# A change to a kernel

A Trainium2 kernel in raw Bass. Each change is traced through the code before it is run; then its result is given, and at the end why.

## The inputs

From the reference program:

~~~python
D_MODEL = 1024
BATCH = 1
SEQ = 128
DEPTH = 1
DEC_BATCH = 1
DEC_SEQ = 2048
PAST_LEN = 128
GRID_W = 64
MIX_W = D_MODEL
ATT_W = MIX_W // 2
RET_W = MIX_W - ATT_W
HEAD_DIM = 64
N_Q_HEADS = ATT_W // HEAD_DIM
N_KV_HEADS = 2
Q_PER_KV = N_Q_HEADS // N_KV_HEADS
KV_W = N_KV_HEADS * HEAD_DIM
N_RET_HEADS = 4
RET_DV = RET_W // N_RET_HEADS
RET_DK = RET_DV // 2
RET_QK_W = N_RET_HEADS * RET_DK
ROPE_THETA = 10000.0
Q_BLOCK = 128
RET_CHUNK = 128
N_EXPERTS = 16
EXPERT_FF = 1024
CAPACITY_FACTOR = 2
EPS = 1e-6
IN_COLS = ATT_W + 2 * KV_W + 2 * RET_QK_W + 2 * RET_W
SPLIT_POINTS = (ATT_W, ATT_W + KV_W, ATT_W + 2 * KV_W, ATT_W + 2 * KV_W + RET_QK_W,
                ATT_W + 2 * KV_W + 2 * RET_QK_W, ATT_W + 2 * KV_W + 2 * RET_QK_W + RET_W)
kernel_name = 'hymba_dit_retention_ec_step'
_drawn_inputs = setup_inputs
def setup_inputs(seed: int = 0) -> dict:
    key = jax.random.key(seed)
    ks = jax.random.split(key, 24)
    f32 = jnp.float32
    def nrm(k, shape, scale):
        return jax.random.normal(k, shape, f32) * scale
    base_decay = np.log(-np.log(1.0 - 2.0 ** (-5.0 - np.arange(N_RET_HEADS)))).astype(np.float32)
    return {
        'x_prompt': nrm(ks[0], (BATCH, SEQ, D_MODEL), 1.0),
        'x_sample': nrm(ks[1], (DEC_BATCH, DEC_SEQ, D_MODEL), 1.0),
        'cache_attn_k': nrm(ks[2], (DEC_BATCH, DEPTH, PAST_LEN, N_KV_HEADS, HEAD_DIM), 1.0),
        'cache_attn_v': nrm(ks[3], (DEC_BATCH, DEPTH, PAST_LEN, N_KV_HEADS, HEAD_DIM), 1.0),
        'state_ret': nrm(ks[4], (DEC_BATCH, DEPTH, 2, N_RET_HEADS, RET_DK, RET_DV), 0.5),
        'c': nrm(ks[5], (DEC_BATCH, D_MODEL), 1.0),
        'c_ctx': nrm(ks[6], (D_MODEL,), 1.0),
        'w_mod': nrm(ks[7], (DEPTH, D_MODEL, 6 * D_MODEL), D_MODEL ** -0.5),
        'b_mod': nrm(ks[8], (DEPTH, 6 * D_MODEL), 0.02),
        'norm1_w': 1.0 + nrm(ks[9], (DEPTH, D_MODEL), 0.02),
        'norm2_w': 1.0 + nrm(ks[10], (DEPTH, D_MODEL), 0.02),
        'w_in': nrm(ks[11], (DEPTH, D_MODEL, IN_COLS), D_MODEL ** -0.5),
        'q_norm_w': 1.0 + nrm(ks[12], (DEPTH, HEAD_DIM), 0.02),
        'k_norm_w': 1.0 + nrm(ks[13], (DEPTH, HEAD_DIM), 0.02),
        'ret_decay_logit': jnp.asarray(base_decay)[None, None, :] + nrm(ks[14], (DEPTH, 2, N_RET_HEADS), 0.1),
        'ret_gn_w': 1.0 + nrm(ks[15], (DEPTH, N_RET_HEADS, RET_DV), 0.02),
        'w_out': nrm(ks[16], (DEPTH, MIX_W, D_MODEL), MIX_W ** -0.5),
        'w_router': nrm(ks[17], (DEPTH, D_MODEL, N_EXPERTS), D_MODEL ** -0.5),
        'w_gate': nrm(ks[18], (DEPTH, N_EXPERTS, D_MODEL, EXPERT_FF), D_MODEL ** -0.5),
        'w_up': nrm(ks[19], (DEPTH, N_EXPERTS, D_MODEL, EXPERT_FF), D_MODEL ** -0.5),
        'w_down': nrm(ks[20], (DEPTH, N_EXPERTS, EXPERT_FF, D_MODEL), EXPERT_FF ** -0.5),
        'norm_f_w': 1.0 + nrm(ks[21], (D_MODEL,), 0.02),
    }
def setup_inputs(seed=0):
    import zlib
    import numpy as np
    out = dict(_drawn_inputs(seed))
    spreads = {}
    factors = {'cache_attn_k': 4.216,
     'cache_attn_v': 4.998,
     'state_ret': 3.215,
     'q_norm_w': 5.374,
     'k_norm_w': 8.168,
     'ret_gn_w': 12.875,
     'norm_f_w': 7.618,
     'norm2_w': 4.208}
    for name, (base, spread) in spreads.items():
        noise = np.random.default_rng([zlib.crc32(name.encode()), seed]).standard_normal(out[name].shape)
        drawn = base * np.exp(spread * noise) if base else spread * noise
        out[name] = __import__('jax').numpy.asarray(drawn.astype(out[name].dtype))
    for name, factor in factors.items():
        out[name] = (out[name] * factor).astype(out[name].dtype)
    return out
~~~

## The kernel

This version passes the check below. Parts that the changes do not touch are left out, as marked.

~~~python
from contextlib import ExitStack
import concourse.bass as bass
from concourse import mybir
P = 128
D = 1024
DC = D // P
T_LAT = 2048
NT = T_LAT // P
T_CTX = 128
NTA = NT + 1
GRID_W = 64
HD = 64
NQ = 8
NKV = 2
QPK = NQ // NKV
NH = NQ + NKV
ATT_W = NQ * HD
KV_W = NKV * HD
RH = 4
DK = 64
DV = 128
RQK = RH * DK
RET_W = RH * DV
IN_COLS = ATT_W + 2 * KV_W + 2 * RQK + 2 * RET_W
QK_W = ATT_W + KV_W
REST_W = IN_COLS - QK_W
NE = 16
FF = 1024
FC = FF // P
CAP = 2 * T_LAT // NE
CAP_CTX = 2 * T_CTX // NE
SLOTS = CAP + CAP_CTX
EPS = 1e-6
# ... lines 34 to 37 left out
I32 = mybir.dt.int32
# ... lines 39 to 48 left out
class Core:
    def __init__(self, nc, ctx):
        self.nc, self.ctx = nc, ctx
        self.own = []
    def sb(self, name, shape, dt=F32):
        return self.ctx.enter_context(self.nc.sbuf_tensor(name, shape, dt))
    def ps(self, name, shape, dt=F32):
        return self.ctx.enter_context(self.nc.psum_tensor(name, shape, dt))
    def sem(self, name):
        self.own.append(self.ctx.enter_context(self.nc.semaphore(name)))
        return self.own[-1]
    def clear(self):
        with self.nc.Block() as block:
            @block.sync
            def _(sp):
                for sem in self.own:
                    self.nc.sync.sem_clear(sem)
    def sems(self, name, n):
        return [self.sem(f"{name}_{i}") for i in range(n)]
# ... lines 68 to 71 left out
def conditioning_and_projection_weights(nc, g, w_hi, w_lo, a):
    with ExitStack() as ctx:
# ... lines 74 to 76 left out
        NB = 4
        rows = k.sb("m_rows", [NV, P])
# ... lines 79 to 81 left out
        raw = [k.sb(f"m_raw{i}", [P, IN_COLS]) for i in range(2)]
# ... lines 83 to 91 left out
        block = blocks.enter_context(nc.Block())
        @block.sync
        def _(sp):
            for n, (v, at) in enumerate([(a["b_mod"][0], 0), (a["norm1_w"][0], NORM1), (a["norm2_w"][0], NORM2),
                                         (a["c"][0], COND), (a["c_ctx"], COND + DC)]):
                m = v.shape[0] // P
                sp.dma_start(rows[at:at + m, :], v.rearrange("(k p) -> k p", p=P)).then_inc(rows_in, 16)
            for b in range(NB):
                sp.dma_start(wm[b][:, :, :], wmod_v[0, b]).then_inc(wm_in[b], 16)
            with sp.Fori(1, NG // NB) as q:
                for b in range(NB):
                    sp.wait_ge(wm_used[b], q)
                    sp.dma_start(wm[b][:, :, :], wmod_v[bass.ds(q, 1), b].rearrange("a p k n -> (a p) k n"))\
                      .then_inc(wm_in[b], 16)
        @block.gpsimd
        def _(pool):
            nc.gpsimd.memset(g["ident"][:, :], 0.0).then_inc(ident_in, 1)
            pool.wait_ge(ident_in, 1)
            nc.gpsimd.affine_select(out=g["ident"][:, :], in_=g["ident"][:, :], compare_op=ALU.not_equal, fill=1.0,
                                    base=0, pattern=[[-1, P]], channel_multiplier=1).then_inc(ident_ok, 1)
        @block.tensor
        def _(pe):
            pe.wait_ge(rows_in, 80)
            pe.wait_ge(ident_ok, 1)
            nc.tensor.transpose(ps_cols[:, :], rows[:, :], g["ident"][0:NV, 0:NV]).then_inc(cols_t, 1)
            pe.wait_ge(c_ok, 1)
            for q in range(NG // NB):
                for b in range(NB):
                    pe.wait_ge(wm_in[b], 16 * (q + 1))
                    for h in range(GC // P):
                        e = (q * NB + b) * (GC // P) + h
                        for c in range(DC):
                            mm = nc.tensor.matmul(ps_mod[:, e, :], wm[b][:, c, h * P:(h + 1) * P], cc[:, c, :],
                                                  start=(c == 0), stop=(c == DC - 1))
                    mm.then_inc(wm_used[b], 1)
        @block.scalar
        def _(act):
            def load(c):
                act.dma_start(raw[c % 2][:, :], a["w_in"][0, c * P:(c + 1) * P, :]).then_inc(raw_in[c % 2], 16)
            load(0)
            load(1)
            act.wait_ge(cols_ok, 1)
            nc.scalar.activation(ce[:, :, :], cols[:, COND:COND + 2 * DC].rearrange("p (s k) -> p k s", s=2), ACT.Exp, scale=-1.0)\
                .then_inc(ce_ok, 1)
            for c in range(DC):
                act.wait_ge(raw_in[c % 2], 16 * (c // 2 + 1))
                nc.scalar.activation(w_hi[:, c, :], raw[c % 2][:, :], ACT.Copy).then_inc(hi_ok, 1)
                if c + 2 < DC:
                    act.wait_ge(lo_ok, c + 1)
                    load(c + 2)
        @block.vector
        def _(dve):
            dve.wait_ge(cols_t, 1)
            nc.vector.tensor_copy(cols[:, :], ps_cols[:, :]).then_inc(cols_ok, 1)
            dve.wait_ge(ce_ok, 1)
            nc.vector.tensor_scalar(ce[:, :, :], ce[:, :, :], 1.0, None, ALU.add).then_inc(c_step, 1)
            dve.wait_ge(c_step, 1)
            nc.vector.reciprocal(ce[:, :, :], ce[:, :, :]).then_inc(c_step, 1)
            dve.wait_ge(c_step, 2)
            nc.vector.tensor_tensor(cc[:, :, :], ce[:, :, :], cols[:, COND:COND + 2 * DC].rearrange("p (s k) -> p k s", s=2),
                                    ALU.mult).then_inc(c_ok, 1)
            for c in range(DC):
                dve.wait_ge(hi_ok, c + 1)
                nc.vector.tensor_tensor(w_lo[:, c, :], raw[c % 2][:, :], w_hi[:, c, :].bitcast(F32), ALU.subtract)\
                    .then_inc(lo_ok, 1)
            for b in range(NB):
                dve.wait_ge(wm_used[b], NG // NB)
            nc.vector.tensor_tensor(g["mod"][:, 0:EARLY, :], ps_mod[:, :, :],
                                    cols[:, 0:EARLY].rearrange("p (e o) -> p e o", o=1).broadcast_to([P, EARLY, 2]),
                                    ALU.add).then_inc(mod_ok, 1)
            dve.wait_ge(mod_ok, 1)
            nc.vector.tensor_scalar(g["gain"][:, 0, :, :], g["mod"][:, SCALE1:SCALE1 + DC, :], 1.0, None, ALU.add).then_inc(mod_ok, 1)
            dve.wait_ge(mod_ok, 2)
            nc.vector.tensor_tensor(g["gain"][:, 0, :, :], g["gain"][:, 0, :, :],
                                    cols[:, NORM1:NORM1 + DC].rearrange("p (e o) -> p e o", o=1).broadcast_to([P, DC, 2]),
                                    ALU.mult).then_inc(mod_ok, 1)
        blocks.close()
        k.clear()
def project(nc, g, w_hi, w_lo, a, s):
    with ExitStack() as ctx:
# ... lines 172 to 174 left out
        junk = k.sb("p_junk", [P, D], BF16)
        ss, ms, rs = (k.sb(f"p_{n}", [P, 2]) for n in ("ss", "ms", "rs"))
        half = k.sb("p_half", [P, NH])
# ... lines 178 to 190 left out
        x_in, rope_in = k.sems("p_x_in", 2), k.sems("p_rope_in", 2)
        w_row_in = k.sem("p_w_row_in")
        sq, mean, rstd = k.sem("p_sq"), k.sem("p_mean"), k.sem("p_rstd")
# ... lines 194 to 206 left out
        block = blocks.enter_context(nc.Block())
# ... lines 208 to 276 left out
        def _(pe):
            def turn(h, j, i):
                pe.wait_ge(xn, i + 1)
                pe.wait_ge(modulated, i * DC)
                for c in range(DC):
                    t = nc.tensor.transpose(psT[:, c, :], x[j][:, c * P:(c + 1) * P], g["ident"][:, :])
                    if c % 4 == 3:
                        t.then_inc(turned, 1)
            def groups(h, j, i, which):
                for n in which:
                    at, w = GROUPS[n]
                    pe.wait_ge(ev[n], i)
                    if n == 0:
                        pe.wait_ge(hi_ok, i + 1)
                        pe.wait_ge(lo_ok, i + 1)
                    for c in range(DC):
                        last = three_pass(nc, psP[n][:, 0:w], h_hi[j][:, c, :], h_lo[j][:, c, :],
                                          w_hi[:, c, at:at + w], w_lo[:, c, at:at + w], c == 0, c == DC - 1)
                    last.then_inc(mm[n], 1)
            turn(0, 0, 0)
            def body(h, j, i):
                groups(h, j, i, (0, 1, 2))
                if not is_ctx(i):
                    turn(*lane(h, j, 1), i + 1)
                groups(h, j, i, (3, 4))
            over_tiles(pe, body)
        @block.scalar
        def _(act):
            def square(h, j, i):
                act.wait_ge(x_in[j], (h + 1) * 16)
                act.wait_ge(sq, i)
                act.wait_ge(mean, i)
                nc.scalar.activation(junk[:, :], x[j][:, :], ACT.Square, accum_out=ss[:, 0:1]).then_inc(sq, 1)
# ... lines 310 to 381 left out
        def _(pool):
# ... lines 383 to 389 left out
            def body(h, j, i):
# ... lines 391 to 405 left out
                if not is_ctx(i):
                    pool.wait_ge(q_w, i + 1)
                    for half_at in range(2):
                        dst = t2[:, :, :].rearrange("p h (r x f) -> p h r x f", r=2, x=2)
# ... lines 410 to 435 left out
def retention(nc, g, a, s):
    with ExitStack() as ctx:
# ... lines 438 to 449 left out
        half = k.sb("r_half", [P, RH])
# ... lines 451 to 462 left out
        junk = k.sb("r_junk", [P, DV], BF16)
# ... lines 464 to 482 left out
        y_ok, c_t, c_ok = (k.sem(f"r_{n}") for n in ("y_ok", "c_t", "c_ok"))
        c_out = k.sems("r_c_out", 2)
        blocks = ctx.enter_context(ExitStack())
        block = blocks.enter_context(nc.Block())
# ... lines 487 to 513 left out
        def _(sp):
# ... lines 515 to 555 left out
            def store(h, off):
                sp.wait_ge(c_ok, 2 * h + off + 1)
                sp.dma_start(rows_of(s["ct"], h, off)[:, 4 * P:], cT[off % 2][:, :, :].rearrange("p c t -> p (c t)"))\
                  .then_inc(c_out[off % 2], 16)
# ... lines 560 to 609 left out
        def _(act):
# ... lines 611 to 633 left out
            def body(h, off):
# ... lines 635 to 638 left out
                for hh in range(RH):
                    if hh > 0 or not known(h, off, 0):
                        act.wait_ge(oss_ok, i * RH + hh)
                    nc.scalar.activation(junk[:, :], ps_o[off % 2][:, hh, :], ACT.Square,
                                         accum_out=oss[:, hh:hh + 1]).then_inc(oss_ok, 1)
# ... lines 644 to 841 left out
KEY_TILES = NT + 1
# ... lines 843 to 855 left out
def attention(nc, g, a, s):
    with ExitStack() as ctx:
# ... lines 858 to 875 left out
        sums, total_s, rsum = k.sb("a_sums", [P, 2, 3]), k.sb("a_total", [P, 2]), k.sb("a_rsum", [P, NQ])
# ... lines 877 to 881 left out
        ps_t = [k.ps(f"a_ps_t{i}", [P, 4, P]) for i in range(2)]
# ... lines 883 to 898 left out
        block = blocks.enter_context(nc.Block())
# ... lines 900 to 966 left out
        def _(sp):
# ... lines 968 to 1002 left out
            def store(t):
                dst = s["ct"][t] if isinstance(t, int) else s["ct"][bass.ds(t, 1)].rearrange("a p n -> (a p) n")
                sp.dma_start(dst[:, 0:4 * P], attT[:, :, :].rearrange("p c t -> p (c t)")).then_inc(att_out, 16)
# ... lines 1006 to 1008 left out
        def _(pool):
            nc.gpsimd.memset(fold[:, :], 0.0).then_inc(fold_ok, 1)
            for half_at in range(2):
                pool.wait_ge(fold_ok, half_at + 1)
                nc.gpsimd.affine_select(out=fold[:, :], in_=fold[:, :], compare_op=ALU.not_equal, fill=1.0,
                                        base=-half_at * HD, pattern=[[-1, HD]], channel_multiplier=1).then_inc(fold_ok, 1)
        @block.tensor
        def _(pe):
# ... lines 1017 to 1066 left out
            def value(t, grp, piece, uses_before):
# ... lines 1068 to 1075 left out
                for c in kts:
                    src = CTX_KEYS if ctx_tile else c
                    for part in (pT_hi, pT_lo):
                        first = piece == 0 and c == kts[0] and part is pT_hi
                        last = part is pT_lo and c == KEY_TILES - 1
# ... lines 1081 to 1145 left out
        def _(act):
# ... lines 1147 to 1167 left out
            def exps(i, h, seg):
# ... lines 1169 to 1173 left out
                nc.scalar.activation(seg_probs(i, h, seg), seg_scores(seg, seg_width(i, seg)), ACT.Exp,
                                     bias=nm[:, h % 2:h % 2 + 1], scale=scale,
                                     accum_out=sums[:, h % 2, seg:seg + 1]).then_inc(exped[seg], 1)
            def leave(i, h, kind, n, b, before):
# ... lines 1178 to 1181 left out
                elif kind == "q":
                    act.wait_ge(filled[b], before + 1)
                    nc.scalar.activation(qT[:, n * 4:n * 4 + 4, :], ps_t[b][:, :, :], ACT.Copy).then_inc(emptied[b], 1)
                elif kind == "out":
# ... lines 1186 to 1188 left out
                    nc.scalar.activation(attT[:, 2 * n:2 * n + 2, :], ps_t[b][:, 0:2, :], ACT.Copy).then_inc(emptied[b], 1)
# ... lines 1190 to 1222 left out
        def _(dve):
            def key_tile(h, off):
# ... lines 1225 to 1227 left out
                row = kv_row[j][:, :].rearrange("p (w v o f) -> p w v o f", w=2, v=NKV, o=1)
# ... lines 1229 to 1258 left out
            def total(i, h):
                n = i * NQ + h
                dve.wait_ge(exped[segs_of(i)[-1]], n + 1)
                nc.vector.reduce_sum(total_s[:, h % 2:h % 2 + 1], sums[:, h % 2, min(segs_of(i)):3], AX).then_inc(sum_ok, 1)
# ... lines 1263 to 1274 left out
            def keep_modulation(i, n, b, before):
                dve.wait_ge(filled[b], before + 1)
                if n == 1:
                    half = halves[:, :, :, :].rearrange("p e s w -> p (e s) w")
                    out = half[:, i, :] if isinstance(i, int) else half[:, bass.ds(i, 1), :].rearrange("p a w -> p (a w)")
                    nc.vector.tensor_copy(out, ps_t[b][0:HALF, 0, 0:2]).then_inc(emptied[b], 1)
# ... lines 1281 to 1287 left out
                nc.vector.tensor_tensor(out, ps_t[b][:, 0, 0:2], bias.broadcast_to([P, 2]), ALU.add).then_inc(emptied[b], 1)
            def second_gain():
# ... lines 1290 to 1296 left out
                nc.vector.tensor_tensor(scale, scale, g["cols"][:, SCALE2:SCALE2 + DC].rearrange("p (e o) -> p e o", o=1)
                                        .broadcast_to([P, DC, 2]), ALU.add).then_inc(whole, 1)
# ... lines 1299 to 1302 left out
                nc.vector.tensor_tensor(g["gain"][:, 1, :, :], g["gain"][:, 1, :, :],
                                        g["cols"][:, NORM2:NORM2 + DC].rearrange("p (e o) -> p e o", o=1)
                                        .broadcast_to([P, DC, 2]), ALU.mult).then_inc(gain_ok, 1)
# ... lines 1306 to 1338 left out
def output_projection(nc, g, a, s):
    with ExitStack() as ctx:
        k = Core(nc, ctx)
        w_hi, w_lo = k.sb("o_w_hi", [P, DC, D], F32R), k.sb("o_w_lo", [P, DC, D], F32R)
        RAW = 4
        raw = [k.sb(f"o_raw{i}", [P, D]) for i in range(RAW)]
# ... lines 1345 to 1350 left out
        x1 = [k.sb(f"o_x1{i}", [P, D]) for i in range(2)]
        xn = [k.sb(f"o_xn{i}", [P, D]) for i in range(2)]
        hT = k.sb("o_hT", [P, DC, P])
        junk = k.sb("o_junk", [P, D], BF16)
        ss, ms, rs, half = (k.sb(f"o_{n}", [P, 1]) for n in ("ss", "ms", "rs", "half"))
# ... lines 1356 to 1358 left out
        ps_t = k.ps("o_ps_t", [P, DC, P])
        ps_r = k.ps("o_ps_r", [P, NE])
        raw_in, wr_in, w_hi_ok, w_lo_ok = k.sems("o_raw_in", RAW), k.sem("o_wr_in"), k.sem("o_w_hi_ok"), k.sem("o_w_lo_ok")
        gate_mm, gate_ok, half_ok = k.sem("o_gate_mm"), k.sem("o_gate_ok"), k.sem("o_half_ok")
        c_in, x_in, c_hi_ok, c_lo_ok = k.sems("o_c_in", 2), k.sems("o_x_in", 2), k.sem("o_c_hi_ok"), k.sem("o_c_lo_ok")
        mixed, gated, x1_ok, sq_ok, ms_ok, rs_ok, xn_ok = (
            k.sem(f"o_{n}") for n in ("mixed", "gated", "x1_ok", "sq_ok", "ms_ok", "rs_ok", "xn_ok"))
        turned, modulated, routed, mx_ok, nm_ok, ex_ok, er_ok, aff_ok = (
            k.sem(f"o_{n}") for n in ("turned", "modulated", "routed", "mx_ok", "nm_ok", "ex_ok", "er_ok", "aff_ok"))
        x1_out, xn_out = k.sems("o_x1_out", 2), k.sems("o_xn_out", 2)
        blocks = ctx.enter_context(ExitStack())
        block = blocks.enter_context(nc.Block())
# ... lines 1371 to 1375 left out
        def _(sp):
            for c in range(DC):
                if c >= RAW:
                    sp.wait_ge(w_lo_ok, c - RAW + 1)
                sp.dma_start(raw[c % RAW][:, :], a["w_out"][0, c * P:(c + 1) * P, :]).then_inc(raw_in[c % RAW], 16)
# ... lines 1381 to 1387 left out
            def load_x(h, off):
                if exists(h, off - 2):
                    sp.wait_ge(x1_ok, 2 * h + off - 1)
                sp.dma_start(x[off % 2][:, :], a["x_prompt"][0] if known(h, off, NT) else pick(x_v, h, off))\
                  .then_inc(x_in[off % 2], 16)
# ... lines 1393 to 1396 left out
            def body(h, off):
# ... lines 1398 to 1402 left out
                sp.dma_start(pick(s["x1"], h, off), x1[off % 2][:, :]).then_inc(x1_out[off % 2], 16)
# ... lines 1404 to 1410 left out
        def _(pool):
            nc.gpsimd.memset(half[:, :], -0.5).then_inc(half_ok, 1)
            pool.wait_ge(half_ok, 1)
            def body(h, off):
                pool.wait_ge(ms_ok, 2 * h + off + 1)
                nc.gpsimd.tensor_tensor(rs[:, :], ms[:, :], half[:, :], ALU.pow).then_inc(rs_ok, 1)
            over_pairs(pool, body, HEAD, PAIRS, TAIL)
        @block.tensor
        def _(pe):
# ... lines 1420 to 1427 left out
            def mix(h, off, n):
# ... lines 1429 to 1436 left out
                for c in range(DC):
                    if known(h, off, 0) and n == 0:
                        pe.wait_ge(w_hi_ok, c + 1)
                        pe.wait_ge(w_lo_ok, c + 1)
# ... lines 1441 to 1473 left out
        def _(act):
            for c in range(DC):
                act.wait_ge(raw_in[c % RAW], 16 * (c // RAW + 1))
                nc.scalar.activation(w_hi[:, c, :], raw[c % RAW][:, :], ACT.Copy).then_inc(w_hi_ok, 1)
# ... lines 1478 to 1484 left out
            def exps(h, off):
# ... lines 1486 to 1489 left out
                nc.scalar.activation(ex[:, :], ps_r[:, :], ACT.Exp, bias=nm[:, :], accum_out=es[:, :]).then_inc(ex_ok, 1)
            def body(h, off):
# ... lines 1492 to 1498 left out
                if not known(h, off, 0):
                    act.wait_ge(sq_ok, i)
                    act.wait_ge(ms_ok, i)
                nc.scalar.activation(junk[:, :], x1[j][:, :], ACT.Square, accum_out=ss[:, :]).then_inc(sq_ok, 1)
# ... lines 1503 to 1512 left out
        def _(dve):
# ... lines 1514 to 1516 left out
            for c in range(DC):
                dve.wait_ge(w_hi_ok, c + 1)
                nc.vector.tensor_tensor(w_lo[:, c, :], raw[c % RAW][:, :], w_hi[:, c, :].bitcast(F32), ALU.subtract)\
                    .then_inc(w_lo_ok, 1)
# ... lines 1521 to 1541 left out
            def body(h, off):
# ... lines 1543 to 1551 left out
                dve.wait_ge(x_in[j], (h + off // 2 + 1) * 16)
                nc.vector.tensor_tensor(x1[j][:, :], x1[j][:, :], x[j][:, :], ALU.add).then_inc(x1_ok, 1)
# ... lines 1554 to 1557 left out
                dve.wait_ge(sq_ok, i + 1)
                if not known(h, off, 0):
                    dve.wait_ge(rs_ok, i)
                nc.vector.tensor_scalar(ms[:, :], ss[:, :], 1.0 / D, EPS, ALU.mult, ALU.add).then_inc(ms_ok, 1)
                if exists(h, off - 1):
                    affinities(h, off - 1)
                dve.wait_ge(rs_ok, i + 1)
                nc.vector.tensor_scalar(xn[j][:, :], x1[j][:, :], rs[:, :], None, ALU.mult).then_inc(xn_ok, 1)
# ... lines 1566 to 1570 left out
def selection(nc, g, a, s):
    with ExitStack() as ctx:
# ... lines 1573 to 1579 left out
        part = k.sb("s_part", [P, 2], BF16)
# ... lines 1581 to 1619 left out
        block = blocks.enter_context(nc.Block())
        @block.sync
        def _(sp):
            for e in range(DC):
                sp.dma_start(wm[:, e, :, :], wmod_v[GATE2 + e]).then_inc(wm_in, 16)
# ... lines 1625 to 1630 left out
        def _(pool):
            for r in range(N_SEARCH + 1):
                nc.gpsimd.memset(bits_i[:, r:r + 1], (1 << N_SEARCH) >> (r + 1)).then_inc(bits_ok, 1)
            nc.gpsimd.iota(dist[:, :], [[1, P]], base=P, channel_multiplier=-1).then_inc(bits_ok, 1)
            nc.gpsimd.memset(ones_f[:, :], 1.0).then_inc(made, 1)
            pool.wait_ge(made, 1)
            nc.gpsimd.affine_select(out=upto_f[:, :], in_=ones_f[:, :], compare_op=ALU.is_ge, fill=0.0, base=0,
                                    pattern=[[1, P]], channel_multiplier=-1).then_inc(made, 1)
            nc.gpsimd.iota(iota_i[:, :], [[1, CAP]], base=0, channel_multiplier=0).then_inc(made, 1)
            nc.gpsimd.iota(row_i[:, :], [[0, 1]], base=0, channel_multiplier=1).then_inc(made, 1)
            nc.gpsimd.iota(tile_i[:, :, :], [[1, NTA], [0, NE]], base=0, channel_multiplier=0).then_inc(made, 1)
        @block.tensor
        def _(pe):
# ... lines 1644 to 1649 left out
            def count(r):
# ... lines 1651 to 1653 left out
                nc.tensor.matmul(ps_cnt[:, 0:2], same[:, :], part[:, :], start=False, stop=True).then_inc(counted, 1)
# ... lines 1655 to 1660 left out
            PLAIN, SHARE = 14, DC // 2
            for r in range(N_SEARCH):
# ... lines 1663 to 1665 left out
                if r >= PLAIN:
                    e, half_at = (r - PLAIN) // 2, (r - PLAIN) % 2
# ... lines 1668 to 1686 left out
            def lists(h, off):
# ... lines 1688 to 1699 left out
                nc.tensor.matmul(ps_got[j][2][0:CAP_CTX, 0:NVAL], hot_c[j][:, :], vals(NT), start=True, stop=True).then_inc(hot_mm, 1)
            over_pairs(pe, lists, 2, (NE - 2) // 2, 0)
        @block.vector
        def _(dve):
# ... lines 1704 to 1708 left out
            nc.vector.memset(less_cap[:, 0:1], -float(CAP)).then_inc(up, 1)
            nc.vector.memset(less_cap[:, 1:2], -float(CAP_CTX)).then_inc(up, 1)
            nc.vector.memset(cap[:, 0:NE], float(CAP)).then_inc(up, 1)
            nc.vector.memset(cap[:, NE:W], float(CAP_CTX)).then_inc(up, 1)
            nc.vector.memset(part[:, :], 0.0).then_inc(up, 1)
# ... lines 1714 to 1720 left out
            nc.vector.tensor_copy(cand[:, :], bits_i[:, 0:1].broadcast_to([P, 2])).then_inc(up, 1)
# ... lines 1722 to 1729 left out
            def search(r):
                nc.vector.tensor_scalar(ge[:, :, :], affT[:, 0:2, :], cf[:, 0:1], None, ALU.is_ge, ALU.add,
                                        accum_out=part[:, 0:1]).then_inc(part_ok, 1)
                nc.vector.tensor_scalar(ge_c[:, :], affT[0:NE, 2, :], cf[0:NE, 1:2], None, ALU.is_ge, ALU.add,
                                        accum_out=part[0:NE, 1:2]).then_inc(part_ok, 1)
# ... lines 1735 to 1745 left out
            nc.vector.tensor_tensor(g["mod"][:, GATE2:6 * DC, :], ps_mod[:, :].rearrange("p (e w) -> p e w", w=2),
                                    g["cols"][:, GATE2:6 * DC].rearrange("p (e o) -> p e o", o=1).broadcast_to([P, DC, 2]),
                                    ALU.add).then_inc(mod_ok, 1)
# ... lines 1749 to 1769 left out
            nc.vector.tensor_tensor(sel[:, :, :], sel[:, :, :], gt[:, :, :], ALU.add).then_inc(pre_in, 1)
# ... lines 1771 to 1795 left out
            def marks(h, off):
# ... lines 1797 to 1799 left out
                for t in range(NTA):
                    at = slot[:, t, e:e + 1] if isinstance(e, int) else slot[:, t, bass.ds(e, 1)]
                    out = hot[j][:, t, :] if t < NT else hot_c[j][:, :]
                    nc.vector.tensor_scalar(out, iota_b[:, 0:out.shape[1]], at, None, ALU.is_equal).then_inc(hot_ok, 1)
# ... lines 1804 to 1809 left out
            link(nc.vector.scalar_tensor_tensor(out=rest[:, 0:3, :].rearrange("p h e -> p e h"), in0=got[:, :, :, 1], scalar=float(P),
                                                in1=got[:, :, :, 0], op0=ALU.mult, op1=ALU.add))
            link(nc.vector.tensor_copy(g["token"][:, :, :].rearrange("p e h -> p h e"), rest[:, 0:3, :]))
            link(nc.vector.tensor_tensor(g["gates"][:, :, :], got[:, :, :, 2], got[:, :, :, 3], ALU.add))
            link(nc.vector.tensor_tensor(g["gates"][:, :, :], g["gates"][:, :, :], got[:, :, :, 4], ALU.add))
        blocks.close()
        k.clear()
def experts(nc, g, a, s):
    with ExitStack() as ctx:
        k = Core(nc, ctx)
        BC = 256
        RING = 4
        PER = 3 * FF // BC
        AHEAD = 3
        ROWS = [P, P, CAP_CTX]
        raw = [k.sb(f"e_raw{i}", [P, DC, BC]) for i in range(RING)]
        w_hi = [k.sb(f"e_w_hi{i}", [P, DC, BC], F32R) for i in range(RING)]
        w_lo = [k.sb(f"e_w_lo{i}", [P, DC, BC], F32R) for i in range(RING)]
        xg = k.sb("e_xg", [P, 3, D])
        xT = k.sb("e_xT", [P, DC, SLOTS])
        x_hi, x_lo = k.sb("e_x_hi", [P, DC, SLOTS], F32R), k.sb("e_x_lo", [P, DC, SLOTS], F32R)
        act_g = [k.sb(f"e_act{i}", [P, SLOTS]) for i in range(2)]
        hT = k.sb("e_hT", [P, 2, SLOTS])
# ... lines 1833 to 1838 stand in the diff
        w_in, w_hi_ok, w_lo_ok, used = k.sems("e_w_in", RING), k.sem("e_w_hi_ok"), k.sem("e_w_lo_ok"), k.sem("e_used")
        x_turned, xT_ok, x_hi_ok, x_lo_ok = (k.sem(f"e_{n}") for n in ("x_turned", "xT_ok", "x_hi_ok", "x_lo_ok"))
# ... lines 1841 to 1846 stand in the diff
        assert NP % BANKS == 0 and PER % RING == 0
        SUMS_AFTER = {0: (0, 1), 1: (2, 3), 2: (4, 5)}
        ROWS_AFTER = {3: (0, 1), 4: (2, 3), 5: (4, 5), 7: (6, 7)}
        def over_experts(eng, body):
            body(0, False)
            with eng.Fori(1, NE - 1) as e:
                body(e, False)
            body(NE - 1, True)
        def weights(n, e):
            w = (a["w_gate"], a["w_up"])[n % 2] if n < 8 else a["w_down"]
            b = n // 2 if n < 8 else n - 8
            w = w[0, e] if isinstance(e, int) else w[0, bass.ds(e, 1)].rearrange("a k n -> (a k) n")
            return w.rearrange("(c p) n -> p c n", p=P)[:, :, b * BC:(b + 1) * BC]
        @block.sync
        def _(sp):
            def body(e, last):
                for n in range(PER):
                    if n >= RING:
                        sp.wait_ge(w_lo_ok, e * PER + n - RING + 1)
                    else:
                        sp.wait_ge(w_lo_ok, e * PER + n - RING + 1)
                    sp.dma_start(raw[n % RING][:, :, :], weights(n, e)).then_inc(w_in[n % RING], 16)
            for n in range(PER):
                if n >= RING:
                    sp.wait_ge(w_lo_ok, n - RING + 1)
# ... lines 1872 to 1877 stand in the diff
            x1_rows = s["x1"].rearrange("t p d -> (t p) d")
            def gather(e):
                if e:
                    pool.wait_ge(x_turned, e * DC)
                for n, m in enumerate(ROWS):
# ... lines 1883 to 1901 stand in the diff
                b = c % 2
                if c == 0:
                    pe.wait_ge(xg_in, (e + 1) * 48)
                if c >= 2:
                    pe.wait_ge(xT_ok, e * 2 * DC + (c - 1) * 2)
                elif not (isinstance(e, int) and e <= 1):
                    pe.wait_ge(yg_ok, (e - 1) * 6)
                elif e == 1:
                    pe.wait_ge(xT_ok, 2 * DC)
                for n, m in enumerate(ROWS):
                    ins = nc.tensor.transpose(ps_t[b][:, n * P:n * P + m], xg[0:m, n, c * P:(c + 1) * P],
                                              g["ident"][0:m, 0:m])
                ins.then_inc(x_turned, 1)
            def turn_sums(e, q):
                n, half_at = q // 2, q % 2
                m = ROWS[n]
# ... lines 1918 to 1920 left out
                if q >= 2:
                    pe.wait_ge(yg_ok, e * 6 + q - 1)
                for c in range(4):
                    ins = nc.tensor.transpose(ps_t[q % 2][0:m, c * P:(c + 1) * P], yT[:, half_at * 4 + c, n * P:n * P + m],
                                              g["ident"][:, :])
                ins.then_inc(y_turned, 1)
            def load_products(e, n, x_h, x_l):
                pe.wait_ge(w_hi_ok, e * PER + n + 1)
                pe.wait_ge(w_lo_ok, e * PER + n + 1)
                for half_at in range(2):
                    q = 2 * n + half_at
                    free_bank(e, q)
                    for c in range(DC):
# ... lines 1934 to 1936 left out
                        r = slice(half_at * P, (half_at + 1) * P)
                        ins = three_pass(nc, ps[q % BANKS][:, 0:SLOTS], w_hi[n % RING][:, c, r], w_lo[n % RING][:, c, r],
# ... lines 1939 to 1967 left out
        def _(act):
            def split(e, n):
                act.wait_ge(w_in[n % RING], (e * (PER // RING) + n // RING + 1) * 16)
                if not (isinstance(e, int) and e == 0 and n < RING):
                    act.wait_ge(mm_done, (e * PER + n - RING + 1) * 2)
                nc.scalar.activation(w_hi[n % RING][:, :, :], raw[n % RING][:, :, :], ACT.Copy).then_inc(w_hi_ok, 1)
            def rows(e, c):
                if c == 0 and not (isinstance(e, int) and e == 0):
                    act.wait_ge(x_lo_ok, e)
                act.wait_ge(x_turned, e * DC + c + 1)
                for lo, hi, who in ((0, CAP, LAT), (CAP, SLOTS, CTX)):
                    nc.scalar.activation(xT[:, c, lo:hi], ps_t[c % 2][:, lo:hi], ACT.Identity,
# ... lines 1980 to 1988 left out
            for c in range(DC):
                rows(0, c)
            rows_hi(0)
            def body(e, last):
                for n in range(PER):
                    if not (last and n + AHEAD >= PER):
                        split(e, n + AHEAD)
                    if not last:
                        for c in ROWS_AFTER.get(n - 1, ()):
                            rows(e + 1, c)
                        if n == 8:
                            rows_hi(e + 1)
                    if n < 8 and n % 2 == 0:
                        for half_at in range(2):
                            q = 2 * n + half_at
                            act.wait_ge(mm_done, e * NP + q + 1)
                            act.wait_ge(prod_ok, e * FC + n if isinstance(n, int) else 0)
                            nc.scalar.activation(act_g[half_at][:, :], ps[q % BANKS][:, 0:SLOTS], ACT.Silu).then_inc(silu_ok, 1)
                    elif n < 8:
                        act.wait_ge(prod_ok, e * FC + n + 1)
                        nc.scalar.activation(h_hi[:, n - 1:n + 1, :], hT[:, :, :], ACT.Copy).then_inc(h_hi_ok, 1)
                    else:
                        for half_at in range(2):
                            q = 2 * n + half_at
                            c = q - 2 * FC
                            act.wait_ge(mm_done, e * NP + q + 1)
                            if c == 0:
                                act.wait_ge(y_turned, e * 6)
# ... lines 2017 to 2023 stand in the diff
                dve.wait_ge(w_hi_ok, e * PER + n + 1)
                nc.vector.tensor_tensor(w_lo[n % RING][:, :, :], raw[n % RING][:, :, :], w_hi[n % RING][:, :, :].bitcast(F32),
                                        ALU.subtract).then_inc(w_lo_ok, 1)
            def rows(e):
                dve.wait_ge(x_hi_ok, e + 1)
                nc.vector.tensor_tensor(x_lo[:, :, :], xT[:, :, :], x_hi[:, :, :].bitcast(F32), ALU.subtract).then_inc(x_lo_ok, 1)
            for n in range(AHEAD):
                split(0, n)
            rows(0)
            def sums(e, q):
                n, half_at = q // 2, q % 2
                m = ROWS[n]
                if q == 0 and not (isinstance(e, int) and e == 0):
                    dve.wait_ge(y_out, e * 48)
# ... lines 2038 to 2045 stand in the diff
                        split(e, n + AHEAD)
                    if not (isinstance(e, int) and e == 0):
                        for q in SUMS_AFTER.get(n - 1, ()):
                            sums(e - 1, q)
                    if n < 8 and n % 2:
                        dve.wait_ge(h_lo_ok, e * 4 + n // 2)
                        for half_at in range(2):
                            q = 2 * n + half_at
                            dve.wait_ge(mm_done, e * NP + q + 1)
                            dve.wait_ge(silu_ok, e * FC + n + half_at)
                            nc.vector.tensor_tensor(hT[:, half_at, :], act_g[half_at][:, :], ps[q % BANKS][:, 0:SLOTS], ALU.mult)\
                                .then_inc(prod_ok, 1)
                        dve.wait_ge(h_hi_ok, e * 4 + n // 2 + 1)
                        nc.vector.tensor_tensor(h_lo[:, n - 1:n + 1, :], hT[:, :, :], h_hi[:, n - 1:n + 1, :].bitcast(F32),
# ... lines 2060 to 2125 stand in the diff
         "ct": nc.dram_tensor("s_ct", (NTA + 1, P, D), F32).ap(),
         "x1": nc.dram_tensor("s_x1", (NTA, P, D), F32).ap(),
         "xn": nc.dram_tensor("s_xn", (NTA, P, D), F32).ap(),
         "ret": nc.dram_tensor("s_ret", (NTA + 1, P, REST_W - KV_W), F32).ap()}
    with ExitStack() as ctx:
        k = Core(nc, ctx)
        g = {"ident": k.sb("ident", [P, P]), "mod": k.sb("mod", [P, 6 * DC, 2]),
             "cols": k.sb("cols", [P, NV]), "cc": k.sb("cc", [P, DC, 2]),
             "gain": k.sb("gain", [P, 2, DC, 2]), "aff": k.sb("aff", [P, NTA, NE]),
             "token": k.sb("token", [P, NE, 3], I32), "gates": k.sb("gates", [P, NE, 3]),
             "xg_in": k.sem("e_xg_in"), "y_out": k.sem("e_y_out")}
        with ExitStack() as c2:
            k2 = Core(nc, c2)
            w_hi = k2.sb("w_in_hi", [P, DC, IN_COLS], F32R)
            w_lo = k2.sb("w_in_lo", [P, DC, IN_COLS], F32R)
            conditioning_and_projection_weights(nc, g, w_hi, w_lo, a)
            project(nc, g, w_hi, w_lo, a, s)
        retention(nc, g, a, s)
        attention(nc, g, a, s)
# ... lines 2145 to 2151 stand in the diff
_OUTS = [("y_prompt", (1, T_CTX, D)), ("y_sample", (1, T_LAT, D)), ("new_attn_k", (1, 1, T_CTX, NKV, HD)),
         ("new_attn_v", (1, 1, T_CTX, NKV, HD)), ("new_ret_state", (1, 1, 2, RH, DK, DV))]
def rope_table():
    import numpy as np
    nf = HD // 4
    freqs = (1.0 / (np.float32(10000.0) ** (np.arange(nf, dtype=np.float32) / np.float32(nf)))).astype(np.float32)
    at = np.arange(T_LAT)
    pos = np.stack([at // GRID_W, at % GRID_W], 1).astype(np.float32)
    ang = (pos[:, :, None] * freqs).astype(np.float32)
    cos, sin = np.cos(ang), np.sin(ang)
    return np.ascontiguousarray(np.stack([np.stack([cos, cos], 2).reshape(T_LAT, HD),
                                          np.stack([-sin, sin], 2).reshape(T_LAT, HD)], 1).astype(np.float32))
def kernel(**inputs):
# ... lines 2165 to 2172 left out
    for name, v in arrays.items():
        a[name[3:]] = nc.dram_tensor(name, v.shape, mybir.dt.from_np(v.dtype), kind="ExternalInput").ap()
    for name, shape in _OUTS:
        a[name] = nc.dram_tensor(f"out_{name}", shape, F32, kind="ExternalOutput").ap()
# ... lines 2177 to 2179 left out
~~~

## The check

Each version is built for the chip and then run in the instruction-level simulator with its race detector on. The run must end, and the outputs must be finite and agree with the reference within bounds. A version can fail by a data race, a semaphore race, a deadlock, NaN or inf, wrong values, a read of memory that it has not written, or a refusal by the build. The simulator fills memory that was never written with NaN and refuses most reads of bytes that still belong to an earlier tile. The race detector takes semaphore waits and drains, with what follows from them, as order. Queue order serves between TensorE's matmuls and transposes, except in the row-tile case below; on another engine it does not order a compute instruction's write after an earlier compute instruction's read, whatever the distance. It also counts as data races, when nothing orders them, two engines on one PSUM bank and 32-partition quadrant, reads included; two matmuls from different row tiles of one tiling mode into one bank and quadrant; and two Pool instructions in which different Q7 cores both read or both write the same 16 partitions, the cores being counted from each operand's start partition. A wait on an engine's compute instruction covers its earlier compute instructions. Most reads of SBUF or PSUM bytes last written under another tensor's name are refused, padding included.

## Change 1, to the kernel above

~~~diff
--- before.py
+++ after.py
@@ -1833,6 +1833,14 @@
         h_hi, h_lo = k.sb("e_h_hi", [P, FC, SLOTS], F32R), k.sb("e_h_lo", [P, FC, SLOTS], F32R)
         yT = k.sb("e_yT", [P, DC, SLOTS])
         yg = k.sb("e_yg", [P, 3, D])
+        OWN, NB, LAST = 4, 8, NE - 1
+        x1_row = [k.sb(f"f_x{i}", [P, D])[:, :] for i in range(OWN)]
+        x1_row += [raw[n][:, c:c + DC // 2, :].rearrange("p c n -> p (c n)") for n in range(2) for c in (0, DC // 2)]
+        junk = k.sb("f_junk", [P, D], BF16)
+        wf = k.sb("f_w", [P, D])
+        half = k.sb("f_half", [P, 1])
+        ctx_row = k.sb("f_ctx_row", [P, 1], I32)
+        ss, ms, rs = (k.sb(f"f_{n}", [P, NTA + 3]) for n in ("ss", "ms", "rs"))
         BANKS = 6
         ps = [k.ps(f"e_ps{i}", [P, 512]) for i in range(BANKS)]
         ps_t = [k.ps(f"e_ps_t{i}", [P, 512]) for i in range(2)]
@@ -1841,6 +1849,10 @@
         xg_in, y_out = g["xg_in"], g["y_out"]
         mm_done, silu_ok, prod_ok, h_hi_ok, h_lo_ok = (k.sem(f"e_{n}") for n in ("mm_done", "silu_ok", "prod_ok", "h_hi_ok", "h_lo_ok"))
         yT_ok, y_turned, yg_ok = (k.sem(f"e_{n}") for n in ("yT_ok", "y_turned", "yg_ok"))
+        wf_in, x1_in, rows_out, lists_out = k.sem("f_w_in"), k.sems("f_x1_in", NB), k.sems("f_rows_out", NB), k.sem("f_lists_out")
+        half_ok, ctx_row_ok = k.sem("f_half_ok"), k.sem("f_ctx_row_ok")
+        sq_ok, ms_ok, rs_ok, normed = (k.sem(f"f_{n}") for n in ("sq_ok", "ms_ok", "rs_ok", "normed"))
+        NORM_AFTER = {6: (0, 1), 7: (2, 3), 8: (4, 5, 6), 9: (7, 8, 9), 10: (10, 11, 12), 11: (13, 14, 15, 16)}
         blocks = ctx.enter_context(ExitStack())
         block = blocks.enter_context(nc.Block())
         NP = 3 * FF // P
@@ -1872,6 +1884,22 @@
                 sp.dma_start(raw[n % RING][:, :, :], weights(n, 0)).then_inc(w_in[n % RING], 16)
             with sp.Fori(1, NE) as e:
                 body(e, False)
+            def load_rows(i):
+                if i >= NB:
+                    sp.wait_ge(rows_out[i % NB], 16 * (i // NB))
+                sp.dma_start(x1_row[i % NB], s["x1"][i]).then_inc(x1_in[i % NB], 16)
+            sp.dma_start(wf[:, :], a["norm_f_w"].rearrange("(o d) -> o d", o=1).broadcast_to([P, D])).then_inc(wf_in, 16)
+            sp.wait_ge(y_out, LAST * 48)
+            for i in range(NB):
+                if i >= OWN:
+                    sp.wait_ge(w_lo_ok, LAST * PER + PER - RING + 1 + (i - OWN) // 2)
+                load_rows(i)
+            for i in range(NTA):
+                sp.wait_ge(normed, i + 1)
+                dst = a["y_prompt"][0] if i == NT else a["y_sample"][0, i * P:(i + 1) * P, :]
+                sp.dma_start(dst, x1_row[i % NB]).then_inc(rows_out[i % NB], 16)
+                if i >= 2 and i - 2 + NB < NTA:
+                    load_rows(i - 2 + NB)
         @block.gpsimd
         def _(pool):
             xn_rows = s["xn"].rearrange("t p d -> (t p) d")
@@ -1883,19 +1911,49 @@
                     pool.indirect_dma_start(xg[0:m, n, :], None, xn_rows,
                                             bass.IndirectOffsetOnAxis(ap=g["token"][0:m, e, n:n + 1], axis=0)).then_inc(xg_in, 16)
             def scatter(e):
-                pool.wait_ge(yg_ok, (e + 1) * 6)
                 if e:
                     pool.wait_ge(y_out, e * 48)
                 for n, m in enumerate(ROWS):
+                    pool.wait_ge(yg_ok, e * 6 + 2 * n + 2)
                     pool.indirect_dma_start(x1_rows, bass.IndirectOffsetOnAxis(ap=g["token"][0:m, e, n:n + 1], axis=0),
                                             yg[0:m, n, :], None, compute_op=ALU.add).then_inc(y_out, 16)
+            def power(i, rows=P):
+                pool.wait_ge(ms_ok, i + 1)
+                nc.gpsimd.tensor_tensor(rs[0:rows, i:i + 1], ms[0:rows, i:i + 1], half[0:rows, :], ALU.pow).then_inc(rs_ok, 1)
+            def scatter_out(n):
+                m = ROWS[n]
+                pool.wait_ge(normed, NTA + n + 1)
+                if n < 2:
+                    dst, row = a["y_sample"][0], g["token"][0:m, LAST, n:n + 1]
+                else:
+                    dst, row = a["y_prompt"][0], ctx_row[0:m, 0:1]
+                pool.indirect_dma_start(dst, bass.IndirectOffsetOnAxis(ap=row, axis=0), yg[0:m, n, :], None)\
+                    .then_inc(lists_out, 16)
+            nc.gpsimd.memset(half[:, :], -0.5).then_inc(half_ok, 1)
             gather(0)
             gather(1)
-            for e in range(NE):
+            for e in range(LAST):
                 if e + 2 < NE:
                     gather(e + 2)
                 scatter(e)
-            pool.wait_ge(y_out, NE * 48)
+            pool.wait_ge(x_turned, NE * DC)
+            pool.wait_ge(y_out, LAST * 48)
+            for n, m in enumerate(ROWS):
+                pool.indirect_dma_start(xg[0:m, n, :], None, x1_rows,
+                                        bass.IndirectOffsetOnAxis(ap=g["token"][0:m, LAST, n:n + 1], axis=0)).then_inc(xg_in, 16)
+            pool.wait_ge(half_ok, 1)
+            for i in range(NTA):
+                power(i)
+            power(NTA)
+            power(NTA + 1)
+            for b in range(NB):
+                pool.wait_ge(rows_out[b], 16 * ((NTA + NB - 1 - b) // NB))
+            pool.wait_ge(ctx_row_ok, 1)
+            scatter_out(0)
+            power(NTA + 2, CAP_CTX)
+            scatter_out(1)
+            scatter_out(2)
+            pool.wait_ge(lists_out, 48)
         @block.tensor
         def _(pe):
             def turn_rows(e, c):
@@ -2017,7 +2075,18 @@
                             for lo, hi, who in ((0, CAP, LAT), (CAP, SLOTS, CTX)):
                                 nc.scalar.activation(yT[:, c, lo:hi], ps[q % BANKS][:, lo:hi], ACT.Copy,
                                                      scale=g["mod"][:, GATE2 + c, who:who + 1]).then_inc(yT_ok, 1)
+                    if last:
+                        for i in NORM_AFTER.get(n, ()):
+                            act.wait_ge(x1_in[i % NB], 16 * (i // NB + 1))
+                            square(i, x1_row[i % NB])
+            def square(i, rows):
+                m = rows.shape[0]
+                act.wait_ge(sq_ok, i)
+                nc.scalar.activation(junk[0:m, :], rows, ACT.Square, accum_out=ss[0:m, i:i + 1]).then_inc(sq_ok, 1)
             over_experts(act, body)
+            for n, m in enumerate(ROWS):
+                act.wait_ge(yg_ok, LAST * 6 + 2 * n + 2)
+                square(NTA + n, yg[0:m, n, :])
         @block.vector
         def _(dve):
             def split(e, n):
@@ -2038,8 +2107,23 @@
                 dve.wait_ge(y_turned, e * 6 + q + 1)
                 gate = g["gates"][0:m, e, n:n + 1] if isinstance(e, int) else \
                     g["gates"][0:m, bass.ds(e, 1), n:n + 1].rearrange("p a n -> p (a n)")
-                nc.vector.tensor_scalar(yg[0:m, n, half_at * 512:(half_at + 1) * 512], ps_t[q % 2][0:m, :], gate, None, ALU.mult)\
-                    .then_inc(yg_ok, 1)
+                part = slice(half_at * 512, (half_at + 1) * 512)
+                if isinstance(e, int) and e == LAST:
+                    dve.wait_ge(xg_in, (NE + 1) * 48)
+                    nc.vector.scalar_tensor_tensor(out=yg[0:m, n, part], in0=ps_t[q % 2][0:m, :], scalar=gate, in1=xg[0:m, n, part],
+                                                   op0=ALU.mult, op1=ALU.add).then_inc(yg_ok, 1)
+                    return
+                nc.vector.tensor_scalar(yg[0:m, n, part], ps_t[q % 2][0:m, :], gate, None, ALU.mult).then_inc(yg_ok, 1)
+            def mean(i, m=P):
+                dve.wait_ge(sq_ok, i + 1)
+                nc.vector.tensor_scalar(ms[0:m, i:i + 1], ss[0:m, i:i + 1], 1.0 / D, EPS, ALU.mult, ALU.add).then_inc(ms_ok, 1)
+            def norm(i, rows):
+                m = rows.shape[0]
+                dve.wait_ge(rs_ok, i + 1)
+                if i == 0:
+                    dve.wait_ge(wf_in, 16)
+                nc.vector.scalar_tensor_tensor(out=rows, in0=rows, scalar=rs[0:m, i:i + 1], in1=wf[0:m, :],
+                                               op0=ALU.mult, op1=ALU.mult).then_inc(normed, 1)
             def body(e, last):
                 for n in range(PER):
                     if not (last and n + AHEAD >= PER):
@@ -2060,66 +2144,26 @@
                                                 ALU.subtract).then_inc(h_lo_ok, 1)
                     if n == 8 and not last:
                         rows(e + 1)
+                    if last:
+                        for i in NORM_AFTER.get(n, ()):
+                            mean(i)
+                            if i:
+                                norm(i - 1, x1_row[(i - 1) % NB])
+            nc.vector.tensor_scalar(ctx_row[0:CAP_CTX, :], g["token"][0:CAP_CTX, LAST, 2:3], -float(T_LAT), None, ALU.add)\
+                .then_inc(ctx_row_ok, 1)
             over_experts(dve, body)
-            for q in range(6):
-                sums(NE - 1, q)
+            norm(NTA - 1, x1_row[(NTA - 1) % NB])
+            for n, m in enumerate(ROWS):
+                sums(LAST, 2 * n)
+                sums(LAST, 2 * n + 1)
+                if n:
+                    mean(NTA + n - 1, ROWS[n - 1])
+            norm(NTA, yg[0:P, 0, :])
+            mean(NTA + 2, CAP_CTX)
+            norm(NTA + 1, yg[0:P, 1, :])
+            norm(NTA + 2, yg[0:CAP_CTX, 2, :])
         blocks.close()
         k.clear()
-def final_norm(nc, g, a, s):
-    with ExitStack() as ctx:
-        k = Core(nc, ctx)
-        B = 4
-        x = [k.sb(f"f_x{i}", [P, D]) for i in range(B)]
-        y = [k.sb(f"f_y{i}", [P, D]) for i in range(B)]
-        junk = k.sb("f_junk", [P, D], BF16)
-        w = k.sb("f_w", [P, D])
-        half = k.sb("f_half", [P, 1])
-        ss, ms, rs = (k.sb(f"f_{n}", [P, B]) for n in ("ss", "ms", "rs"))
-        w_in, x_in, y_out, half_ok = k.sem("f_w_in"), k.sems("f_x_in", B), k.sems("f_y_out", B), k.sem("f_half_ok")
-        sq_ok, ms_ok, rs_ok, y_ok = (k.sem(f"f_{n}") for n in ("sq_ok", "ms_ok", "rs_ok", "y_ok"))
-        block = ctx.enter_context(nc.Block())
-        @block.sync
-        def _(sp):
-            sp.dma_start(w[:, :], a["norm_f_w"].rearrange("(o d) -> o d", o=1).broadcast_to([P, D])).then_inc(w_in, 16)
-            for i in range(NTA):
-                if i >= B:
-                    sp.wait_ge(y_ok, i - B + 1)
-                sp.dma_start(x[i % B][:, :], s["x1"][i]).then_inc(x_in[i % B], 16)
-        @block.gpsimd
-        def _(pool):
-            nc.gpsimd.memset(half[:, :], -0.5).then_inc(half_ok, 1)
-            pool.wait_ge(half_ok, 1)
-            for i in range(NTA):
-                b = slice(i % B, i % B + 1)
-                pool.wait_ge(ms_ok, i + 1)
-                nc.gpsimd.tensor_tensor(rs[:, b], ms[:, b], half[:, :], ALU.pow).then_inc(rs_ok, 1)
-        @block.scalar
-        def _(act):
-            def store(i):
-                act.wait_ge(y_ok, i + 1)
-                dst = a["y_prompt"][0] if i == NT else a["y_sample"][0, i * P:(i + 1) * P, :]
-                act.dma_start(dst, y[i % B][:, :]).then_inc(y_out[i % B], 16)
-            for i in range(NTA):
-                act.wait_ge(x_in[i % B], 16 * (i // B + 1))
-                act.wait_ge(sq_ok, i)
-                nc.scalar.activation(junk[:, :], x[i % B][:, :], ACT.Square, accum_out=ss[:, i % B:i % B + 1]).then_inc(sq_ok, 1)
-                if i >= 1:
-                    store(i - 1)
-            store(NT)
-            for b in range(B):
-                act.wait_ge(y_out[b], 16 * ((NTA + B - 1 - b) // B))
-        @block.vector
-        def _(dve):
-            dve.wait_ge(w_in, 16)
-            for i in range(NTA):
-                b = slice(i % B, i % B + 1)
-                dve.wait_ge(sq_ok, i + 1)
-                nc.vector.tensor_scalar(ms[:, b], ss[:, b], 1.0 / D, EPS, ALU.mult, ALU.add).then_inc(ms_ok, 1)
-                dve.wait_ge(rs_ok, i + 1)
-                if i >= B:
-                    dve.wait_ge(y_out[i % B], 16 * (i // B))
-                nc.vector.scalar_tensor_tensor(out=y[i % B][:, :], in0=x[i % B][:, :], scalar=rs[:, b], in1=w[:, :],
-                                               op0=ALU.mult, op1=ALU.mult).then_inc(y_ok, 1)
 def build(nc, a):
     s = {"q": nc.dram_tensor("s_q", (NTA + 1, P, ATT_W), F32).ap(),
          "kv": nc.dram_tensor("s_kv", (NTA + 1, P, 2 * KV_W), F32).ap(),
@@ -2145,7 +2189,6 @@
         output_projection(nc, g, a, s)
         selection(nc, g, a, s)
         experts(nc, g, a, s)
-        final_norm(nc, g, a, s)
 _INS = ["x_prompt", "x_sample", "cache_attn_k", "cache_attn_v", "state_ret", "c", "c_ctx", "w_mod", "b_mod",
         "norm1_w", "norm2_w", "w_in", "q_norm_w", "k_norm_w", "ret_decay_logit", "ret_gn_w", "w_out", "w_router",
         "w_gate", "w_up", "w_down", "norm_f_w"]
~~~

### Trace

1. The diff, in order.
   - Setup adds `x1_row`: 4 own buffers, plus 4 halves of `raw[0]` and `raw[1]`. It adds `junk`, `wf`, `half`, `ctx_row`, three 20-column statistics, 24 semaphores and `NORM_AFTER`.
   - Sync loads `s["x1"]` tiles and stores normalised tiles.
   - Pool waits per list inside `scatter`, skips the scatter of expert 15, gathers x1 rows into `xg`, and adds `power` and `scatter_out`.
   - Scalar adds `square`.
   - Vector adds the x1 row in the last `sums`, then `mean`, `norm` and `ctx_row`.
   - `final_norm` and its call go.

2. Space, bytes per partition. `raw`, `w_hi` and `w_lo` take 3*32768 = 98304. `xg` takes 12288, `xT` 8704, `x_hi`/`x_lo` 17408, `act_g` 2176, `hT` 2176, `h_hi`/`h_lo` 17408, `yT` 8704 and `yg` 12288, giving 179456. New are 16384 + 2048 + 4096 + 8 + 240 = 22776, giving 202232. The printed `g` tensors take about 2.9 KiB (`cols` near 320), so about 205100. The Trainium skill gives about 208 KiB usable, 212992. Close to 8 KiB stays free, and padding of a few small tensors does not use it.

3. Do the `raw` halves collide with weights? `raw[n][:, c:c + DC // 2, :]` is 4*256 = 1024 floats, one row of D. Unit n of expert 15 makes `w_lo_ok` 180+n+1. `raw[0]` is last used by n=8, value 189; `raw[1]` by n=9, value 190. Sync waits 15*12+12-4+1 = 189 for i=4,5 and 190 for i=6,7. The Vector subtraction itself waited `w_hi_ok`, so Scalar's read is covered too. The name stays `raw`, so no foreign bytes are read.

4. Do x1 reads race the accumulates? Scatters 0..14 give `y_out` 15*48 = 720. Sync waits `LAST * 48` = 720 before the first load, and Pool waits the same before its gather. Expert 15 no longer writes x1. The new per-list wait `e * 6 + 2 * n + 2` matches `yg_ok` after both halves of list n: 2, 4, 6 for e=0 and 86, 88, 90 for e=14. `yg` is reused only after `dve.wait_ge(y_out, e * 48)`.

5. `xg` reuse. Gather 15 is issued in the trip e=13, total 768, which PE awaits for expert 15. The new gather follows `x_turned` 128, meaning all 16*8 calls of `turn_rows` are complete, so its increments cannot satisfy PE's 768. DVE waits (16+1)*48 = 816, the exact total. `sums(14, q)` in the last body takes the old branch, since 14 is not `LAST`.

6. Ring of rows. Sync loads 0..7 first. At i=2 it waits `normed` 3, stores, then load 8 waits `rows_out[0]` 16. At i=10 load 16 waits `rows_out[0]` 32. Slot 0 stores 0, 8, 16, so 48; Pool waits 16*(24//8) = 48. Slots 1..7 have two stores, and 16*((24-b)//8) = 32. On each semaphore the second store comes after the wait for the first, so one transfer per slot semaphore is in flight.

7. Can the last body deadlock? x1 loads need the scatter of 14, whose `sums` finish at DVE n=3; the squares start at n=6. At n=6 Scalar has done split(9) and its silu before square(0). DVE does split(9), raising `w_lo_ok` to 190, before mean(0), so sync gets past loads 6 and 7.
   - At n=7 DVE makes the products and Scalar issues `h_hi` before square(2).
   - At n=8 split(11) precedes the norms on both engines, so PE has every weight.
   - Square i for i≥8 needs norm(i-6): square 8 needs norm(2), done with mean(3) at n=7; square 9 needs norm(3), made in n=8; square 16 needs norm(10), made in n=10.
   - mean(j) then norm(j-1) needs square j and Pool's power(j-1). `NORM_AFTER` counts 2+2+3+3+3+4 = 17. No cycle.

8. Pool's place in that chain. Before power(0) it waits `x_turned` 128, finished with PE's expert-15 row turns, and `y_out` 720. Neither depends on a norm. `half` is written and waited by `half_ok`. Each power uses its own column and starts at partition 0 on every operand, so the Q7 cores keep to their own partitions.

9. The tail.
   - DVE: norm(16); sums 0,1; sums 2,3; mean(17); sums 4,5; mean(18); norm(17); mean(19); norm(18); norm(19).
   - Scalar square(17) waits `yg_ok` 92, square(18) 94, square(19) 96.
   - Pool: power(17), power(18), `rows_out`, `scatter_out(0)` at `normed` 18, power(19) at `ms_ok` 20, `scatter_out(1)` at 19, `scatter_out(2)` at 20.
   - norm(17) needs `rs_ok` 18 only. norm(19) needs power(19), after `scatter_out(0)`, which needs norm(17). That closes.
   - PE's `yg_ok` waits for q≥2 are 91..94, made by earlier sums, and nothing DVE waits for between sums needs later transposes. Part of the PE tail is left out and untouched.

10. In-place norms. `norm` overwrites `x1_row` or `yg` after `rs_ok` i+1, which follows power, `ms_ok`, mean, `sq_ok` and the square that read the row; the square followed `x1_in` or `yg_ok`. So the DMA landing and DVE's own earlier `yg` writes are both ordered. This matters because the Trainium skill warns that Vector's DRAIN does not make a same-engine read safe. `wf` is waited at i=0. `junk` is rewritten only after `sq_ok` i.

11. Operand rules. The new `scalar_tensor_tensor` takes one PSUM tensor, one SBUF tensor and an SBUF scalar, all from partition 0, output SBUF. The norm's two SBUF inputs also start in quadrant 0, so the Vector quadrant hazard is absent. `ctx_row` is int32 minus 2048, exact in fp32. Its rows 0:16 are written, and the scatter reads 0:16 after `ctx_row_ok`.

12. Values. Expert 15's tokens get gate*y + x1, then the norm. The stale tile rows are stored first, and `scatter_out` overwrites them after all `rows_out`. Context tokens run from 2048 (tile NT), so subtracting `T_LAT` gives 0..127 in `y_prompt`. Is a duplicate index possible between `scatter_out(0)` and `(1)`, unordered writes into `y_sample`? The two lists are different slots of one expert's selection, and each selected token has one slot, so destinations are distinct. The earlier accumulates were likewise issued three at a time into x1. Whether the detector compares actual rows is a small remaining risk. `lists_out` 48 is awaited before the block ends.

13. Weighing. No fault was found. The riskiest new access is the DMA into the halves of `raw[0]` and `raw[1]` while expert 15 still runs; it is closed by `sp.wait_ge(w_lo_ok, LAST * PER + PER - RING + 1 + (i - OWN) // 2)`. Next are the overwriting scatters, closed by Pool's loop over `rows_out[b]`. The forecast is a pass, with residual risk in the two unordered indirect writes.

Verdict before the run: it passes the check (chance of passing: 84 in 100).

### Result

The version passed the check. It also gave the right result on a Trainium2 chip.

## Why change 1 passed

A near version deadlocked:

~~~text
DeadlockException: Deadlock detected!
simulate(): machine quiescent with 6 timeline(s) still parked — deadlock:
  Core 0: DVE waits for SP, SP waits for DVE.
  The program has branches, so an instruction said to be still to come may never run.
  Core 0: DVE is stuck at I-14343 (EventSemaphore, just before kernel.py:2094): f_w_in (Sem126) is 0 and must be >= 16. SP I-11079 (DMACopy, kernel.py:1891) would add 16, but comes 36 instructions after I-10999, where SP is stuck.
[cut]
~~~

From that version to this one:

~~~diff
--- before.py
+++ after.py
@@ -2121,4 +2121,6 @@
                 m = rows.shape[0]
                 dve.wait_ge(rs_ok, i + 1)
+                if i == 0:
+                    dve.wait_ge(wf_in, 16)
                 nc.vector.scalar_tensor_tensor(out=rows, in0=rows, scalar=rs[0:m, i:i + 1], in1=wf[0:m, :],
                                                op0=ALU.mult, op1=ALU.mult).then_inc(normed, 1)
@@ -2150,5 +2152,4 @@
             nc.vector.tensor_scalar(ctx_row[0:CAP_CTX, :], g["token"][0:CAP_CTX, LAST, 2:3], -float(T_LAT), None, ALU.add)\
                 .then_inc(ctx_row_ok, 1)
-            dve.wait_ge(wf_in, 16)
             over_experts(dve, body)
             norm(NTA - 1, x1_row[(NTA - 1) % NB])
~~~

The version holds because Vector asks for `wf_in` only inside `norm`, at `i == 0`, in unit n=6 of expert 15. Sync issues the `wf` load after its whole weight loop, and that loop is paced by `w_lo_ok`, which Vector raises. The loop's last wait is 15*12+11-4+1 = 188. By `norm(0)` Vector has done split(9) of expert 15, so `w_lo_ok` is 190. Sync can therefore pass the loop and issue the load without anything further from Vector.

The near version had `dve.wait_ge(wf_in, 16)` before `over_experts(dve, body)`. There Vector had made only three splits, so `w_lo_ok` was 3. Sync's opening loop waits `n - RING + 1`, which is 4 at n=7. The message shows the cycle: DVE is stuck with `wf_in` still 0 (the code names that semaphore `f_w_in`), and the DMACopy that would raise it comes 36 instructions after I-10999, where SP is stuck. That I-10999 is this n=7 wait is likely; the message as shown does not name its semaphore.

The deciding rule comes from the code: each engine runs its stream in order, so a wait must not stand before work that the signalling engine needs first. The removed `final_norm` also had Vector wait for the weight first, but its Sync issued that load first, behind no wait on Vector.

The trace in hindsight. The forecast was right. Step 7 came nearest to deciding it: it found `w_lo_ok` at 190 before `mean(0)` and followed the loads, squares, powers and norms without a cycle. But it never set the `wf` load's place behind Sync's weight loop against Vector's wait; step 10 says only that `wf` is waited at i=0. Step 13 names the `raw` halves as the riskiest access instead. The pass settles the doubt of steps 12 and 13 about the two unordered indirect writes for this checker, and the run on the chip gave the right result too. Step 2 left `cols` approximate and step 9 relied on partly omitted PE lines; the build and the run bear both out.

To carry over. When a separate phase is merged into a running pipeline, compare where a one-time load is issued on its queue with where its consumer first waits. Check that every wait ahead of the load can be met by what the consumer has already done.
